# A change to a kernel

A Trainium2 kernel in Tile. Each change is traced through the code before it is run; then its result is given, and at the end why.

## The inputs

From the reference program:

~~~python
D_MODEL = 1024
BATCH = 1
SEQ = 256
DEPTH = 2
D_FF = 2816
NORM_EPS = 1e-6
NSA_HEADS = 8
NSA_KV_HEADS = 2
NSA_GROUP = NSA_HEADS // NSA_KV_HEADS
NSA_HEAD_DIM = 64
CMP_BLOCK = 32
CMP_STRIDE = 16
SEL_BLOCK = 64
SEL_TOPK = 16
WINDOW = 512
Q_BLOCK = 128
ROPE_THETA = 10000.0
FORCE_SCORE = 1e4
SSD_HEADS = 16
SSD_HEAD_DIM = 64
SSD_D_INNER = SSD_HEADS * SSD_HEAD_DIM
SSD_GROUPS = 2
SSD_STATE = 128
SSD_CONV = 4
SSD_CHUNK = 128
SSD_NORM_EPS = 1e-5
RWKV_HEAD_DIM = 64
RWKV_HEADS = D_MODEL // RWKV_HEAD_DIM
DECAY_LORA = 64
AAA_LORA = 64
GATE_LORA = 160
RWKV_GN_EPS = 64e-5
N_EVEN = (DEPTH + 1) // 2
N_ODD = DEPTH // 2
NSA_Q_W = NSA_HEADS * NSA_HEAD_DIM
NSA_KV_W = NSA_KV_HEADS * NSA_HEAD_DIM
SSD_XBC = SSD_D_INNER + 2 * SSD_GROUPS * SSD_STATE
IN_SPLITS = (NSA_Q_W, NSA_KV_W, NSA_KV_W, NSA_KV_W, NSA_KV_W, NSA_KV_W, NSA_KV_W,
             NSA_HEADS * 3, SSD_D_INNER, SSD_XBC, SSD_HEADS)
IN_WIDTH = sum(IN_SPLITS)
MIX_OUT_WIDTH = NSA_Q_W + SSD_D_INNER
~~~

The reference program's inputs, by name, type and shape:

~~~text
x: float32 [1, 256, 1024]
norm_gains: float32 [2, 6, 1024]
ffn1_w_gate: float32 [2, 1024, 2816]
ffn1_w_up: float32 [2, 1024, 2816]
ffn1_w_down: float32 [2, 2816, 1024]
ffn2_w_gate: float32 [2, 1024, 2816]
ffn2_w_up: float32 [2, 1024, 2816]
ffn2_w_down: float32 [2, 2816, 1024]
ab_w_in: float32 [1, 1024, 3880]
a_cmp_pe_k: float32 [1, 32, 64]
a_cmp_w1_k: float32 [1, 2048, 64]
a_cmp_w2_k: float32 [1, 64, 64]
a_cmp_pe_v: float32 [1, 32, 64]
a_cmp_w1_v: float32 [1, 2048, 64]
a_cmp_w2_v: float32 [1, 64, 64]
b_conv_w: float32 [1, 4, 1, 1536]
b_conv_b: float32 [1, 1536]
b_dt_bias: float32 [1, 16]
b_a_log: float32 [1, 16]
b_d_skip: float32 [1, 16]
b_norm_w: float32 [1, 1024]
ab_w_out: float32 [1, 1536, 1024]
c_mu: float32 [1, 6, 1024]
c_w_r: float32 [1, 1024, 1024]
c_w_k: float32 [1, 1024, 1024]
c_w_v: float32 [1, 1024, 1024]
c_w_o: float32 [1, 1024, 1024]
c_w0: float32 [1, 1024]
c_w1: float32 [1, 1024, 64]
c_w2: float32 [1, 64, 1024]
c_a0: float32 [1, 1024]
c_a1: float32 [1, 1024, 64]
c_a2: float32 [1, 64, 1024]
c_g1: float32 [1, 1024, 160]
c_g2: float32 [1, 160, 1024]
c_k_k: float32 [1, 1024]
c_k_a: float32 [1, 1024]
c_r_k: float32 [1, 16, 64]
c_ln_g: float32 [1, 1024]
c_ln_b: float32 [1, 1024]
~~~

## The kernel

This version passes the check below. Parts that the changes do not touch are left out, as marked.

~~~python
from contextlib import ExitStack, contextmanager
import numpy as np
import concourse.bass as bass
import concourse.tile as tile
from concourse import mybir
from concourse._compat import with_exitstack
from concourse.masks import make_identity
F32 = mybir.dt.float32
F32R = mybir.dt.float32r
I32 = mybir.dt.int32
AF = mybir.ActivationFunctionType
ALU = mybir.AluOpType
PSUM = bass.MemoryType.PSUM
P = 128
S = 256
D = 1024
FF = 2816
KD = D // P
NT = S // P
RING = 4
RINGX = 6
# ... lines 22 to 33 left out
def _mix0_units():
    w = ("ab_w_in", 0)
    qc = Q_COLS
    kc, vc, ks, vs, kw, vw, gl, z, xbc, dt = 512, 640, 768, 896, 1024, 1152, 1280, 1304, 2328, 3864
    kv = [(o, o + 128) for o in (kc, ks, kw, vc)]
    gcols = [(gl + 3 * (4 * v + g) + b, gl + 3 * (4 * v + g) + b + 1) for b in range(3) for g in range(4) for v in range(2)]
    rest = [(vs, vs + 128), (vw, vw + 128)] + gcols + [(dt, dt + 16)]
# ... lines 41 to 47 left out
def _weight_units():
    a, b, c, o = _mix0_units()
    sq = lambda n: [((n, 0), k, 1, [(0, D)]) for k in range(KD)]
# ... lines 51 to 63 left out
def _unit_array(inputs, unit):
# ... lines 65 to 67 left out
    src, k0, kt, cols = unit
# ... lines 69 to 74 left out
    return np.concatenate(parts, axis=2)
def _unit_cols(unit):
    if len(unit) == 3:
        return 1, D
    src, k0, kt, cols = unit
    n = len(src) if isinstance(src[0], tuple) else 1
    return kt, n * sum(hi - lo for lo, hi in cols)
class _Trunk:
    def __init__(self, ctx, tc, x, wst, rows, pv, tabs, cw, lw, out):
        self.tc, self.nc = tc, tc.nc
        self.x, self.wst, self.rows, self.out = x, wst, rows, out
        self.pv, self.tabs, self.cw, self.lw = pv, tabs, cw, lw
# ... lines 87 to 90 left out
        self.rings = []
        self.sm = pool("sm", 4)
        self.xp = pool("xp", 4)
        self.ringa = pool("ringa", RING)
        self.ident = self.cp.tile([P, P], F32, name="ident")
# ... lines 96 to 99 left out
    def unit(self, unit):
# ... lines 101 to 106 left out
        ring = self.rings[self.count % len(self.rings)]
# ... lines 108 to 118 left out
    def row(self, i, n=D, tag="grow", bufs=2, pool=None):
        t = (pool or self.wk).tile([P, n], F32, name="grow", tag=tag, bufs=bufs)
        self.nc.sync.dma_start(t, self.rows[i, :n].partition_broadcast(P))
        return t
    def rsqrt(self, ss, n, scale, eps):
        nc = self.nc
        h = self.sm.tile([P, n], F32, name="rs_h", tag=f"rs_h{n}")
        y = self.sm.tile([P, n], F32, name="rs_y", tag=f"rs_y{n}")
        a = self.sm.tile([P, n], F32, name="rs_a", tag=f"rs_a{n}")
        src = ss[0]
        if len(ss) == 2:
            nc.vector.tensor_add(h, ss[0], ss[1])
            src = h
        nc.vector.tensor_scalar(h, src, 0.5 * scale, 0.5 * eps, op0=ALU.mult, op1=ALU.add)
        nc.vector.tensor_scalar(y.bitcast(I32), h.bitcast(I32), -0.5, float(0x5F3759DF - 0x400000 - 0x80000000),
                                op0=ALU.mult, op1=ALU.add)
        for _ in range(3):
            if n == 1:
                nc.vector.scalar_tensor_tensor(a, y, h, y, op0=ALU.mult, op1=ALU.mult)
            else:
                nc.vector.tensor_mul(a, y, y)
# ... lines 140 to 145 stand in the diff
        for i, s in enumerate(src):
            junk = self.wk.tile([P, 512], F32, name="junk", tag="junk", bufs=1)
            nc.scalar.activation(junk, s, AF.Square, accum_out=st[:, i:i + 1])
        return [st[:, 0:1], st[:, 1:2]]
    def prenorm(self, t, grow, kind):
        nc = self.nc
        xs = self.xs[t]
        halves = [slice(512 * h, 512 * h + 512) for h in range(2)]
        stats = lambda: self.rsqrt(self.sumsq([xs[:, sl] for sl in halves]), 1, 1.0 / D, 1e-6)
        r = None if kind == "ffn" else stats()
        if t == 0 and kind == "plain":
            self.hT = self.xp.tile([P, KD, S + 1], F32, name="hT", tag="x8")
            nc.gpsimd.memset(self.hT[:, :, 0:1], 0.0)
        elif t == 0:
            self.xt = [self.xp.tile([P, KD, S], F32R, name=n, tag="x8") for n in ("xth", "xtl")]
        ts = slice(P * t, P * t + P)
        for h, sl in enumerate(halves):
            xn = self.wk.tile([P, 512], F32, name="xn", tag="w2k", bufs=3)
            if kind == "ffn":
                nc.vector.tensor_mul(xn, xs[:, sl], grow[:, sl])
            else:
                nc.vector.scalar_tensor_tensor(xn, xs[:, sl], r, grow[:, sl], op0=ALU.mult, op1=ALU.mult)
            if kind == "plain":
                tp = self.tpp.tile([P, 4, P], F32, name="tp", tag="tp")
# ... lines 170 to 180 left out
        tp = self.tpp.tile([P, 4, P], F32, name="tp", tag="tp")
# ... lines 182 to 199 left out
    def lagged(self, units, work, lag):
        pend = []
        for i, u in enumerate(units):
            w = self.unit(u)
            work(0, i, w)
            pend.append((i, w))
            if len(pend) > lag:
                work(1, *pend.pop(0))
        return lambda: [work(1, *p) for p in pend]
    def ffn(self, units, gpost, xt, last, kind=None, after=None):
        nc, tc = self.nc, self.tc
        st = {}
        hth = {}
        htl = {}
        def chunk_end(t, c, gate, up, n):
# ... lines 215 to 222 left out
            tp = self.tpp.tile([P, 4, P], F32, name="tp", tag="tp")
            for j in range(nj):
                nc.tensor.transpose(tp[:, j, :], sg[:, P * j:P * j + P], self.ident)
            ts = slice(P * t, P * t + P)
            nc.scalar.copy(hth[c][:, :nj, ts], tp[:, :nj, :])
            nc.vector.tensor_sub(htl[c][:, :nj, ts], tp[:, :nj, :], hth[c][:, :nj, ts].bitcast(F32))
        def work(t, i, w):
            wh, wl = w
            xh, xl, _ = xt[t]
            ts = slice(P * t, P * t + P)
            if i < 44:
                c, ph = (i // 8, i % 8) if i < 40 else (5, i - 40)
                m, h = ph // 4, ph % 4
                if h == 0:
                    st[t, m] = self.acc.tile([P, 512], F32, name="acc", tag="acc")
# ... lines 238 to 245 left out
            else:
                ft = i - 44
                if ft == 0:
                    for h in range(2):
                        st[t, "y", h] = self.acc.tile([P, 512], F32, name="acc", tag="acc")
# ... lines 251 to 254 left out
        with self.psum(6, 0), self.ring(RINGX), tc.tile_pool(name="hp", bufs=1, reuse_waits="tile") as hp, self.work_pool():
            if xt is None:
                g = self.row(0)
                xt = [self.prenorm(t, g, "ffn") for t in range(NT)]
            grow_post = self.row(gpost)
            rest = self.lagged(units, work, RING + RINGX - 2)
            return self.finish(lambda t: [st[t, "y", 0], st[t, "y", 1]], rest, grow_post, True, last, kind, after)
    def finish(self, y, rest, grow_post, half, last, kind=None, after=None):
        nc = self.nc
        grow = None if last is None else self.row(last)
        nxt = []
        for t in range(NT):
            if t == 1:
                rest()
            self.postnorm(t, y(t), grow_post, half)
            if last is None:
                nc.sync.dma_start(self.out[P * t:P * t + P, :], self.xs[t])
            else:
                nxt.append(self.prenorm(t, grow, kind))
                if after:
                    after(t)
        return nxt
    def work_pool(self):
        return self.set_pool("wk", self.tc.tile_pool(name="wk", bufs=2, reuse_waits="tile"))
    @contextmanager
    def set_pool(self, name, pool):
        with pool as p:
# ... lines 282 to 292 stand in the diff
    @contextmanager
    def psum(self, acc, fill):
        tc = self.tc
        with tc.tile_pool(name="acc", bufs=acc, space=PSUM, reuse_waits="tile") as self.acc, tc.tile_pool(name="tpp", bufs=2, space=PSUM, reuse_waits="tile") as self.tpp:
            if fill:
                with tc.tile_pool(name="fill", bufs=fill, space=PSUM, reuse_waits="tile") as self.fill:
                    yield
            else:
                yield
    def mix0(self, ph, gpost, xt, last):
        nc, tc = self.nc, self.tc
        f2 = lambda a: a.rearrange("p a b -> p (a b)")
# ... lines 305 to 317 stand in the diff
        tabs = mx.tile([P, 956], F32, name="tabs")
        nc.sync.dma_start(tabs, self.tabs[:, 0:956])
        pv = mx.tile([P, 108], F32, name="pv")
        nc.sync.dma_start(pv, self.pv[:, 0:108])
        small = mx.tile([P, 32], F32, name="small")
        nc.sync.dma_start(small, self.rows[12, :32].partition_broadcast(P))
        rope = lambda t, k: tabs[:, 192 * t + 96 * k:192 * t + 96 * k + 96]
# ... lines 325 to 341 stand in the diff
            v = src.rearrange("p (h c d) -> p h c d", c=2, d=32)
            cb = tb[:, None, 0:32].to_broadcast([P, 2 * n, 32])
            r = b4([64 * n], "rp")
            nc.vector.tensor_mul(dst.rearrange("p (h d) -> p h d", d=32), src.rearrange("p (h d) -> p h d", d=32), cb)
            rv = r.rearrange("p (h c d) -> p h c d", c=2, d=32)
            for c in range(2):
                nc.vector.tensor_mul(rv[:, :, c, :], v[:, :, 1 - c, :],
                                     tb[:, None, 32 + 32 * c:64 + 32 * c].to_broadcast([P, n, 32]))
            nc.vector.tensor_add(dst, dst, r)
        def qkv_end(t, c, a):
            ts = slice(P * t, P * t + P)
            if c == 0:
                q = b4([512], "q")
                do_rope(t, 0, a, 8, q)
                tp = tpt()
                for j in range(4):
                    nc.tensor.transpose(tp[:, j, :], q[:, P * j:P * j + P], self.ident)
                nc.scalar.copy(qT[:, :, ts], tp)
            elif c == 1:
                k = b4([384], "k")
                do_rope(t, 1, a[:, 0:384], 6, k)
                d = b4([4, 2, 64], "d")
# ... lines 364 to 369 left out
                for j in range(4):
                    nc.tensor.transpose(tp[:, j, :], d[:, j].rearrange("p a b -> p (a b)"), self.ident)
                nc.scalar.copy(cst[0:64, :, ts], tp[0:64])
                if t == 0:
                    nc.scalar.copy(cst[64:128, :, 0:127], tp[64:128, :, 1:128])
                else:
                    nc.scalar.copy(cst[64:128, :, 127:255], tp[64:128])
                tp = tpt()
                for j in range(2):
                    nc.tensor.transpose(tp[:, j, :], k[:, P * (j + 1):P * (j + 2)], self.ident)
                for v in range(2):
                    vs = slice(64 * v, 64 * v + 64)
                    nc.scalar.copy(kTz[vs, v, :, ts], tp[vs, 0:2, :])
            else:
                nc.scalar.copy(vtok[:, t, :], a[:, 0:256])
                nc.scalar.copy(gl[:, t, :], a[:, 256:280])
                nc.vector.tensor_add(dtr[:, t, :], a[:, 280:296], small[:, 0:16])
        def work_a(t, i, w):
            wh, wl = w
            xh, xl, _ = xt[t]
            c, h = i // 4, i % 4
            n = wh.shape[2]
            if h == 0:
                st[t] = acc()
            for k in range(2):
                kk = 2 * h + k
# ... lines 396 to 407 stand in the diff
            a = self.fill.tile([P, S], F32, name="fill", tag="fill")
# ... lines 409 to 430 stand in the diff
            nc.gpsimd.memset(kcz, 0.0)
            for s in range(2):
                hid_ps = acc()[0:64]
                w1 = cwp[:, 1024 * s:1024 * s + 1024].rearrange("p (j e) -> p j e", e=64)
                for j in range(16):
                    r = cst[:, 2 * s:2 * s + 2, 2 * j:2 * j + 225:16]
# ... lines 437 to 446 stand in the diff
                        nc.tensor.matmul(ps[64 * v:64 * v + 64, 0:15], w2[0:64], hid[0:64, v, :], start=True, stop=True)
                    else:
                        for i in range(v, 4, 2):
                            nc.tensor.matmul(ps[32 * i:32 * i + 15, 64 * v:64 * v + 64], hid[64:128, v, :], w2[64:128],
                                             start=True, stop=True)
                for v in range(2):
                    if s == 0:
                        nc.vector.tensor_copy(kcz[64 * v:64 * v + 64, v, :], ps[64 * v:64 * v + 64, 0:15])
# ... lines 455 to 490 stand in the diff
                sv = [s[:, i, :] for i in range(4)]
            else:
                sv = []
                for v in range(2):
                    s = acc((2, S))
                    nc.tensor.matmul(s, qT[:, g, ts], kTz[:, v], start=True, stop=True)
                    sv += [s[:, b, :] for b in range(2)]
            pr = b4([4, ns], "pr")
            sm = self.sm.tile([P, 4, 4], F32, name="s4", tag="s4")
            for i in range(4):
                nc.vector.tensor_tensor_reduce(pr[:, i, :], sv[i], cmask[:, 256 - ns:256], 1.0, -3e38,
                                               op0=ALU.add, op1=ALU.max, accum_out=sm[:, 0, i:i + 1])
            nc.vector.tensor_scalar(sm[:, 1, :], sm[:, 0, :], -1.0, None, op0=ALU.mult)
            for i in range(4):
                nc.scalar.activation(pr[:, i, :], pr[:, i, :], AF.Exp, bias=sm[:, 1, i:i + 1], accum_out=sm[:, 2, i:i + 1])
            nc.vector.reciprocal(sm[:, 3, :], sm[:, 2, :])
# ... lines 507 to 513 stand in the diff
                tp = tpt()
                for i in range(4):
                    nc.tensor.transpose(tp[:, i, :], prf[:, P * (4 * h + i):P * (4 * h + i) + P], self.ident)
                (nc.vector.tensor_copy if h else nc.scalar.copy)(pT[:, 4 * h:4 * h + 4, :], tp)
            op = acc()
            for v in range(2):
                vs = slice(64 * v, 64 * v + 64)
                for b in range(2):
                    for blk in range(nb):
# ... lines 523 to 593 stand in the diff
                                 dst_[:, 8 * g:8 * g + 8, None].to_broadcast([P, 8, 64]))
# ... lines 595 to 664 stand in the diff
    def mix(self, i, t, tmp):
        nc = self.nc
        X = self.xp.tile([P, 2, KD, P], F32R, name="mix", tag="x8")
        for hf in range(2):
            m = tmp([4, P], "mixt")
            for k in range(4):
                kk = 4 * hf + k
                nc.scalar.activation(m[:, k, :], self.hT[:, kk, 1 + P * t:1 + P * t + P], AF.Copy, scale=self.mu[:, 1, 8 * i + kk:8 * i + kk + 1])
            for k in range(4):
                kk = 4 * hf + k
                nc.vector.scalar_tensor_tensor(m[:, k, :], self.hT[:, kk, P * t:P * t + P], self.mu[:, 0, 8 * i + kk:8 * i + kk + 1], m[:, k, :],
                                               op0=ALU.mult, op1=ALU.add)
            ks = slice(4 * hf, 4 * hf + 4)
            nc.scalar.copy(X[:, 0, ks], m)
            nc.vector.tensor_sub(X[:, 1, ks], m, X[:, 0, ks].bitcast(F32))
        return X
    def mix1_start(self, t):
        self.mixk[t] = self.mix(2, t, lambda s, n: self.wk.tile([P] + s, F32, name=n, tag="w2k", bufs=3))
    def tscale(self, src, dst, scale):
        nc = self.nc
        for h in range(2):
            tp = self.tpp.tile([P, 4, P], F32, name="tp", tag="tp")
            for j in range(4):
                nc.tensor.transpose(tp[:, j, :], src[:, 512 * h + P * j:512 * h + P * j + P], self.ident)
            nc.vector.tensor_mul(dst[:, 4 * h:4 * h + 4, :], tp, scale[:, 4 * h:4 * h + 4, :])
    def mix1(self, ph, gpost, last):
# ... lines 691 to 695 left out
        f2 = lambda a: a.rearrange("p a b -> p (a b)")
        keep = ExitStack()
        keep.enter_context(self.psum(6, 0))
        self.rings = [self.ringa]
        kp = keep.enter_context(tc.tile_pool(name="kp", bufs=1, reuse_waits="tile"))
        slot = lambda shape, name: kp.tile([P] + shape, F32, name=name, tag="s", bufs=SLOTS)
        srow = lambda i: self.row(i, pool=kp, tag="s", bufs=SLOTS)
        acc = lambda shape=(512,): self.acc.tile([P] + list(shape), F32, name="acc", tag="acc")
# ... lines 704 to 715 left out
        mp = r1.enter_context(tc.tile_pool(name="mp", bufs=1, reuse_waits="tile"))
# ... lines 717 to 721 left out
        def proj_a(name, i, evac, first=None):
            st = {}
            X = first or {}
# ... lines 725 to 747 left out
        for j, i in enumerate((1, 4)):
            for t in range(NT):
                X = self.mix(i, t, mt)
# ... lines 751 to 759 left out
        for t in range(NT):
# ... lines 761 to 782 left out
            kk, sq = slot([D], "kk"), slot([D], "sq")
# ... lines 784 to 855 left out
        for t in range(NT):
            X = self.mix(5, t, mt)
# ... lines 858 to 863 left out
            tp = self.tpp.tile([P, 4, P], F32, name="tp", tag="tp")
# ... lines 865 to 879 left out
        cw = r2.enter_context(tc.tile_pool(name="cw", bufs=2, reuse_waits="tile"))
        big = lambda name: self.xp.tile([P, 4, 4, P], F32, name=name, tag="x8")
        oTh, oTl = [self.xp.tile([P, KD, S], F32R, name=n, tag="x8") for n in ("oTh", "oTl")]
# ... lines 883 to 911 left out
        for src, d in ((gaT[0], gtk), (beT[0], btk)):
            for h in range(2):
                tp = self.tpp.tile([P, 4, P], F32, name="tp", tag="tp")
# ... lines 915 to 917 left out
        def quarter(c, half):
# ... lines 919 to 933 left out
            xp = acc()
# ... lines 935 to 945 left out
            yp = acc()
# ... lines 947 to 952 left out
            if c == 0:
# ... lines 954 to 959 left out
                ms = slice(4 * half, 4 * half + 4)
# ... lines 961 to 965 left out
            sq = cw.tile([P, 512], F32, name="sq", tag="sq", bufs=1)
# ... lines 967 to 979 left out
        with self.psum(6, 0), self.ring(RINGX), self.work_pool():
            st = {}
            grow_post = self.row(gpost)
            def work_o(t, i, w):
# ... lines 984 to 989 left out
            rest = self.lagged(ph["m1o"], work_o, RING + RINGX - 2)
            return self.finish(lambda t: st[t], rest, grow_post, False, last, "ffn")
    def run(self):
# ... lines 993 to 1000 left out
        ph = _weight_units()
# ... lines 1002 to 1010 left out
def _arrays(inputs):
# ... lines 1012 to 1018 left out
    pv = np.concatenate([
# ... lines 1020 to 1026 left out
    ], axis=1)
# ... lines 1028 to 1035 left out
def _tables():
# ... lines 1037 to 1043 left out
        for scale in (f(0.125), f(1)):
# ... lines 1045 to 1049 left out
    smask = np.where(low.T, f(0), neg)
    triu = low.T.astype(f)
    cm = [(16 * np.arange(15)[None, :] + 31 <= (i + P * t)[:, None]) for t in range(NT)]
    cadd = [np.where(m, f(0), neg) for m in cm]
    cmul = [m.astype(f) for m in cm]
# ... lines 1055 to 1078 left out
~~~

## The check

Each version is built for the chip and then run in the instruction-level simulator with its race detector on. The run must end, and the outputs must be finite and agree with the reference within bounds. A version can fail by a data race, a semaphore race, a deadlock, NaN or inf, wrong values, a read of memory that it has not written, or a refusal by the build. The simulator fills memory that was never written with NaN and refuses most reads of bytes that still belong to an earlier tile. Tile gives a tile its slot at its first write; tiles of one tag take their slots in the order in which the code first writes them, while other ready work may be reordered; a deadlock over slots is found when the kernel is built. The race detector takes semaphore waits and drains, with what follows from them, as order. Queue order serves between TensorE's matmuls and transposes, except in the row-tile case below; on another engine it does not order a compute instruction's write after an earlier compute instruction's read, whatever the distance. It also counts as data races, when nothing orders them, two engines on one PSUM bank and 32-partition quadrant, reads included; two matmuls from different row tiles of one tiling mode into one bank and quadrant; and two Pool instructions in which different Q7 cores both read or both write the same 16 partitions, the cores being counted from each operand's start partition. A wait on an engine's compute instruction covers its earlier compute instructions. Most reads of SBUF or PSUM bytes last written under another tensor's name are refused, padding included.

## Change 1, to the kernel above

~~~diff
--- before.py
+++ after.py
@@ -140,6 +140,9 @@
                 nc.vector.tensor_mul(a, a, h)
             nc.vector.scalar_tensor_tensor(y, a, -1.5, y, op0=ALU.add, op1=ALU.mult)
         return y
+    def sigmoid(self, dst, src):
+        self.nc.scalar.activation(dst, src, AF.Tanh, scale=0.5)
+        self.nc.scalar.activation(dst, dst, AF.Copy, scale=0.5, bias=0.5)
     def sumsq(self, src):
         nc = self.nc
         st = self.sm.tile([P, 2], F32, name="st", tag="st")
@@ -282,11 +285,11 @@
             setattr(self, name, p)
             yield
     @contextmanager
-    def ring(self, extra):
+    def ring(self, extra, **kw):
         with ExitStack() as es:
             self.rings = [self.ringa]
             if extra:
-                b = es.enter_context(self.tc.tile_pool(name="ringb", bufs=extra, reuse_waits="tile"))
+                b = es.enter_context(self.tc.tile_pool(name="ringb", bufs=extra, reuse_waits="tile", **kw))
                 self.rings = [self.ringa, b] * RING + [b] * (extra - RING)
             yield
             self.rings = [self.ringa]
@@ -305,13 +308,11 @@
         f3 = lambda a: a.rearrange("p a b c -> p (a b c)")
         es = ExitStack()
         es.enter_context(self.psum(4, 2))
-        self.rings = [self.ringa]
-        mx = es.enter_context(tc.tile_pool(name="mx", bufs=1, reuse_waits="tile"))
-        tmp = ExitStack()
-        mw = tmp.enter_context(tc.tile_pool(name="mw", bufs=2, reuse_waits="tile"))
-        b4 = lambda shape, name: mw.tile([P] + shape, F32, name=name, tag="b4", bufs=5)
-        t2 = lambda shape, name: mw.tile([P] + shape, F32, name=name, tag="t2", bufs=4)
-        t1 = lambda shape, name: mw.tile([P] + shape, F32, name=name, tag="t1", bufs=4)
+        pool = lambda stack, name, **kw: stack.enter_context(tc.tile_pool(name=name, bufs=1, reuse_waits="tile", **kw))
+        mx = pool(es, "mx")
+        sa = ExitStack()
+        ma = pool(sa, "ma", side="right")
+        b4 = lambda shape, name: ma.tile([P] + shape, F32, name=name, tag="b4", bufs=6)
         acc = lambda shape=(512,): self.acc.tile([P] + list(shape), F32, name="acc", tag="acc")
         tpt = lambda: self.tpp.tile([P, 4, P], F32, name="tp", tag="tp")
         st = {}
@@ -325,17 +326,23 @@
         o = 384
         cmask, smask, triu = tabs[:, o:o + 256], tabs[:, o + 256:o + 384], tabs[:, o + 384:o + 512]
         o += 512
-        cadd = [tabs[:, o + 15 * t:o + 15 * t + 15] for t in range(NT)]
-        cmul = [tabs[:, o + 30 + 15 * t:o + 45 + 15 * t] for t in range(NT)]
-        convw = pv[:, 0:48].rearrange("p (m i) -> p m i", i=4)
-        convb, dskip, normw = pv[:, 48:60], pv[:, 60:68], pv[:, 68:76]
+        cadd = tabs[:, o:o + 30].rearrange("p (t c) -> p t c", t=NT)
+        cmul = tabs[:, o + 30:o + 60].rearrange("p (t c) -> p t c", t=NT)
+        conv = mx.tile([P, 60], F32, name="conv")
+        nc.vector.tensor_scalar(conv, pv[:, 0:60], 0.5, None, op0=ALU.mult)
+        convw, convb = conv[:, 0:48].rearrange("p (m i) -> p m i", i=4), conv[:, 48:60]
+        dskip, normw = pv[:, 60:68], pv[:, 68:76]
         pe = [pv[:, 76:92], pv[:, 92:108]]
-        qT = mx.tile([P, 4, S], F32, name="qT")
-        kTz = mx.tile([P, 2, 2, S], F32, name="kTz")
-        vtok = mx.tile([P, NT, 256], F32, name="vtok")
-        cst = mx.tile([P, 4, S], F32, name="cst")
+        identr = mx.tile([P, P], F32R, name="identr")
+        nc.vector.tensor_copy(identr, self.ident)
+        smaskr = mx.tile([P, P], F32R, name="smaskr")
+        nc.vector.tensor_copy(smaskr, smask)
         gl = mx.tile([P, NT, 24], F32, name="gl")
         dtr = mx.tile([P, NT, 16], F32, name="dtr")
+        qT = ma.tile([P, 4, S], F32, name="qT")
+        kTz = ma.tile([P, 2, 2, S], F32, name="kTz")
+        vtok = ma.tile([P, NT, 256], F32, name="vtok")
+        cst = ma.tile([P, 4, S], F32, name="cst")
         nc.gpsimd.memset(kTz, 0.0)
         def do_rope(t, k, src, n, dst):
             tb = rope(t, k)
@@ -396,12 +403,13 @@
                 self.mm3(st[t][:, :n], xh[:, kk, :], xl[:, kk, :], wh[:, k, :], wl[:, k, :], kk == 0, kk == 7)
             if h == 3:
                 qkv_end(t, c, st[t])
-        self.lagged(ph["m0a"], work_a, RING - 1)()
-        oTh = mx.tile([P, 4, S], F32R, name="oTh")
-        oTl = mx.tile([P, 4, S], F32R, name="oTl")
-        xsT = mx.tile([P, 8, S], F32, name="xsT")
-        bcT = mx.tile([P, 4, S], F32, name="bcT")
-        zsT = mx.tile([P, 8, S], F32, name="zsT")
+        with self.ring(RINGX):
+            self.lagged(ph["m0a"], work_a, RING + RINGX - 2)()
+        mb = pool(es, "mb")
+        oTh = mb.tile([P, 4, S], F32R, name="oTh")
+        oTl = mb.tile([P, 4, S], F32R, name="oTl")
+        xsT = mb.tile([P, 8, S], F32, name="xsT")
+        bcT = mb.tile([P, 4, S], F32, name="bcT")
         xh2, xl2 = self.xt
         def proj_b(unit):
             wh, wl = self.unit(unit)
@@ -409,22 +417,27 @@
             for k in range(8):
                 self.mm3(a, wh[:, k, :], wl[:, k, :], xh2[:, k, :], xl2[:, k, :], k == 0, k == 7)
             return a
-        def do_xbc(i, unit):
-            a = proj_b(unit)
+        def do_xbc(i):
+            a = proj_b(ph["m0x"][i])
             m = [8, 9, 10, 11, 0, 1, 2, 3, 4, 5, 6, 7][i]
-            xp = mw.tile([P, S + 3], F32, name="xp", tag="xpad")
-            nc.gpsimd.memset(xp[:, 0:3], 0.0)
-            nc.scalar.copy(xp[:, 3:], a)
             c = xsT[:, m, :] if m < 8 else bcT[:, m - 8, :]
-            nc.vector.tensor_scalar(c, xp[:, 0:S], convw[:, m, 0:1], convb[:, m:m + 1], op0=ALU.mult, op1=ALU.add)
-            for i in range(1, 4):
-                nc.vector.scalar_tensor_tensor(c, xp[:, i:i + S], convw[:, m, i:i + 1], c, op0=ALU.mult, op1=ALU.add)
-        cwp = mx.tile([P, 2048 + 64], F32, name="cwp", tag="xd8")
+            nc.scalar.activation(c, a, AF.Identity, scale=convw[:, m, 3:4], bias=convb[:, m:m + 1])
+            for d in range(1, 4):
+                nc.vector.scalar_tensor_tensor(c[:, d:], a[:, 0:S - d], convw[:, m, 3 - d:4 - d], c[:, d:], op0=ALU.mult, op1=ALU.add)
+            th = mx.tile([P, S], F32, name="th", tag="th", bufs=2)
+            nc.scalar.activation(th, c, AF.Tanh)
+            nc.vector.scalar_tensor_tensor(c, th, 1.0, c, op0=ALU.add, op1=ALU.mult)
+        def do_z(i):
+            a = proj_b(ph["m0z"][i])
+            th = mx.tile([P, S], F32, name="th", tag="th", bufs=2)
+            nc.scalar.activation(th, a, AF.Tanh, scale=0.5)
+            nc.vector.scalar_tensor_tensor(zsT[:, i, :], th, 1.0, a, op0=ALU.add, op1=ALU.mult)
+        cwp = ma.tile([P, 2048 + 64], F32, name="cwp")
         nc.sync.dma_start(cwp, self.cw)
-        kcz = mx.tile([P, 2, 15], F32, name="kcz")
-        vrep = mx.tile([P, 4, 64], F32, name="vrep")
-        gates = mx.tile([P, NT, 24], F32, name="gates")
-        nc.scalar.activation(gates, gl, AF.Sigmoid)
+        kcz = ma.tile([P, 2, 15], F32, name="kcz")
+        vrep = ma.tile([P, 4, 64], F32, name="vrep")
+        gates = ma.tile([P, NT, 24], F32, name="gates")
+        self.sigmoid(gates, gl)
         def compress():
             w2 = cwp[:, 2048:2112]
             nc.gpsimd.memset(vrep, 0.0)
@@ -437,10 +450,15 @@
                     nc.tensor.matmul(hid_ps[:, 0:30], w1[:, j, :], r, start=j == 0, stop=j == 15)
                 for j in range(16):
                     nc.tensor.matmul(hid_ps[:, 32:33], w1[:, j, :], pe[s][:, j:j + 1], start=j == 0, stop=j == 15)
-                bias = self.sm.tile([64, 1], F32, name="cb", tag="cb")
-                nc.vector.tensor_copy(bias, hid_ps[:, 32:33])
-                hid = t1([2, 15], "hid")
-                nc.scalar.activation(f2(hid)[64 * s:64 * s + 64], hid_ps[:, 0:30], AF.Silu, bias=bias)
+                bias = self.sm.tile([64, 2], F32, name="cb", tag="cb")
+                nc.vector.tensor_copy(bias[:, 0:1], hid_ps[:, 32:33])
+                nc.vector.tensor_scalar(bias[:, 1:2], bias[:, 0:1], 0.5, None, op0=ALU.mult)
+                hid = ma.tile([P, 2, 15], F32, name="hid", tag="hid", bufs=2)
+                hv = f2(hid)[64 * s:64 * s + 64]
+                ht = ma.tile([64, 2, 30], F32, name="ht", tag="ht", bufs=2)
+                nc.scalar.activation(ht[:, 0, :], hid_ps[:, 0:30], AF.Tanh, scale=0.5, bias=bias[:, 1:2])
+                nc.scalar.activation(ht[:, 1, :], hid_ps[:, 0:30], AF.Identity, scale=0.5, bias=bias[:, 1:2])
+                nc.vector.scalar_tensor_tensor(hv, ht[:, 0, :], 1.0, ht[:, 1, :], op0=ALU.add, op1=ALU.mult)
                 ps = acc()
                 for v in range(2):
                     if s == 0:
@@ -455,36 +473,36 @@
                     else:
                         for i in range(v, 4, 2):
                             nc.vector.tensor_copy(vrep[32 * i:32 * i + 15, i, :], ps[32 * i:32 * i + 15, 64 * v:64 * v + 64])
-        compress()
-        def attend_cmp(t):
-            ts = slice(P * t, P * t + P)
-            pc = t1([8, 32], "pc")
+        pcT = [ma.tile([P, 2, P], F32, name=f"pcT{t}") for t in range(NT)]
+        def attend_cmp():
+            pc = ma.tile([P, NT, 8, 32], F32, name="pc")
             nc.gpsimd.memset(pc, 0.0)
-            sc = acc((4, 2, 16))
-            for g in range(4):
-                nc.tensor.matmul(sc[:, g, :, 0:15], qT[:, g, ts], kcz, start=True, stop=True)
-            sb = t1([8, 15], "scb")
-            c8 = self.sm.tile([P, 4, 8], F32, name="c8", tag="c8")
-            nc.vector.tensor_add(sb, sc.rearrange("p g v c -> p (g v) c")[:, :, 0:15], cadd[t][:, None, :].to_broadcast([P, 8, 15]))
-            nc.vector.tensor_reduce(c8[:, 0, :], sb, axis=mybir.AxisListType.X, op=ALU.max)
-            nc.vector.tensor_sub(sb, sb, c8[:, 0, :, None].to_broadcast([P, 8, 15]))
+            sc = acc((NT, 8, 16))
+            for t in range(NT):
+                for g in range(4):
+                    nc.tensor.matmul(sc[:, t, 2 * g:2 * g + 2, 0:15], qT[:, g, P * t:P * t + P], kcz, start=True, stop=True)
+            sb = ma.tile([P, NT, 8, 15], F32, name="scb")
+            sh = [P, NT, 8, 15]
+            c8 = self.sm.tile([P, 4, NT, 8], F32, name="c8", tag="c8")
+            nc.vector.tensor_add(sb, sc[:, :, :, 0:15], cadd[:, :, None, :].to_broadcast(sh))
+            nc.vector.tensor_reduce(c8[:, 0], sb, axis=mybir.AxisListType.X, op=ALU.max)
+            nc.vector.tensor_sub(sb, sb, c8[:, 0, :, :, None].to_broadcast(sh))
             nc.scalar.activation(sb, sb, AF.Exp)
-            nc.vector.tensor_mul(sb, sb, cmul[t][:, None, :].to_broadcast([P, 8, 15]))
-            nc.vector.tensor_reduce(c8[:, 1, :], sb, axis=mybir.AxisListType.X, op=ALU.add)
-            nc.vector.tensor_scalar(c8[:, 1, :], c8[:, 1, :], 1e-30, None, op0=ALU.max)
-            nc.vector.reciprocal(c8[:, 2, :], c8[:, 1, :])
-            nc.vector.tensor_mul(c8[:, 3, :], c8[:, 2, :], gates[:, t, 0:8])
-            nc.vector.tensor_mul(pc[:, :, 0:15], sb, c8[:, 3, :, None].to_broadcast([P, 8, 15]))
-            pcT = mx.tile([P, 2, P], F32, name="pcT", tag="pcT", bufs=2)
+            nc.vector.tensor_mul(sb, sb, cmul[:, :, None, :].to_broadcast(sh))
+            nc.vector.tensor_reduce(c8[:, 1], sb, axis=mybir.AxisListType.X, op=ALU.add)
+            nc.vector.tensor_scalar(c8[:, 1], c8[:, 1], 1e-30, None, op0=ALU.max)
+            nc.vector.reciprocal(c8[:, 2], c8[:, 1])
+            nc.vector.tensor_mul(c8[:, 3], c8[:, 2], gates[:, :, 0:8])
+            nc.vector.tensor_mul(pc[:, :, :, 0:15], sb, c8[:, 3, :, :, None].to_broadcast(sh))
             tp = tpt()
-            for h in range(2):
-                nc.tensor.transpose(tp[:, h, :], f2(pc[:, 4 * h:4 * h + 4, :]), self.ident)
-            nc.scalar.copy(pcT, tp[:, 0:2, :])
-            return pcT
-        def attend(t, g, pcT):
+            for t in range(NT):
+                for h in range(2):
+                    nc.tensor.transpose(tp[:, 2 * t + h, :], pc[:, t, 4 * h:4 * h + 4, :].rearrange("p a b -> p (a b)"), self.ident)
+            for t in range(NT):
+                nc.scalar.copy(pcT[t], tp[:, 2 * t:2 * t + 2, :])
+        def scores(t, g):
             ts = slice(P * t, P * t + P)
             ns = P * (t + 1)
-            nb = t + 1
             if t == 0:
                 s = acc((4, P))
                 nc.tensor.matmul(s.rearrange("p (v b) n -> p v b n", v=2), qT[:, g, ts], kTz[:, :, :, 0:P], start=True, stop=True)
@@ -507,7 +525,14 @@
             gv = gates[:, t, 8:24].rearrange("p (b j) -> p j b", b=2)[:, 2 * g:2 * g + 2, :]
             nc.vector.tensor_mul(sm[:, 3, :].rearrange("p (v b) -> p v b", v=2), sm[:, 3, :].rearrange("p (v b) -> p v b", v=2), gv)
             for i in range(4):
-                nc.vector.tensor_scalar(pr[:, i, :], pr[:, i, :], sm[:, 3, i:i + 1], None, op0=ALU.mult)
+                if i % 2:
+                    nc.scalar.activation(pr[:, i, :], pr[:, i, :], AF.Copy, scale=sm[:, 3, i:i + 1])
+                else:
+                    nc.vector.tensor_scalar(pr[:, i, :], pr[:, i, :], sm[:, 3, i:i + 1], None, op0=ALU.mult)
+            return pr
+        def values(t, g, pr):
+            ts = slice(P * t, P * t + P)
+            nb = t + 1
             pT = b4([4 * nb, P], "pT")
             prf = f2(pr)
             for h in range(nb):
@@ -523,71 +548,83 @@
                         nc.tensor.matmul(op[vs, 0:P], vtok[:, blk, P * b + 64 * v:P * b + 64 * v + 64],
                                          pT[:, (2 * v + b) * nb + blk, :], start=b + blk == 0, stop=False)
                 j = 2 * g + v
-                nc.tensor.matmul(op[vs, 0:P], vrep[:, j % 4, :], pcT[:, j // 4, :], start=False, stop=True)
+                nc.tensor.matmul(op[vs, 0:P], vrep[:, j % 4, :], pcT[t][:, j // 4, :], start=False, stop=True)
             nc.scalar.copy(oTh[:, g, ts], op[:, 0:P])
             nc.vector.tensor_sub(oTl[:, g, ts], op[:, 0:P], oTh[:, g, ts].bitcast(F32))
-        pcT = [attend_cmp(t) for t in range(NT)]
-        for t in range(NT):
-            for g in range(4):
-                attend(t, g, pcT[t])
-        for i, u in enumerate(ph["m0x"]):
-            do_xbc(i, u)
-        nc.scalar.activation(bcT, bcT, AF.Silu)
-        for h in range(2):
-            nc.scalar.activation(xsT[:, 4 * h:4 * h + 4, :], xsT[:, 4 * h:4 * h + 4, :], AF.Silu)
         dt = mx.tile([P, NT, 16], F32, name="dt")
         da = mx.tile([P, NT, 16], F32, name="da")
         aexp = mx.tile([P, 16], F32, name="aexp")
         e, s1, s2, pl = [mx.tile([P, NT, 16], F32, name=f"sp{i}") for i in range(4)]
-        nc.scalar.activation(aexp, small[:, 16:32], AF.Exp)
-        nc.vector.scalar_tensor_tensor(f2(e), f2(dtr), -1.0, f2(dtr), op0=ALU.mult, op1=ALU.max)
-        nc.scalar.activation(e, e, AF.Exp, scale=-1.0)
-        nc.vector.tensor_scalar(s1, e, 2.0, None, op0=ALU.add)
-        nc.vector.reciprocal(s1, s1)
-        nc.vector.tensor_mul(s1, s1, e)
-        nc.vector.tensor_mul(s2, s1, s1)
-        nc.vector.tensor_scalar(pl, s2, 1.0 / 17, 1.0 / 15, op0=ALU.mult, op1=ALU.add)
-        for n in (13, 11, 9, 7, 5, 3, 1):
-            nc.vector.tensor_mul(pl, pl, s2)
-            nc.vector.tensor_scalar(pl, pl, 1.0 / n, None, op0=ALU.add)
-        nc.vector.scalar_tensor_tensor(f2(pl), f2(pl), 2.0, f2(s1), op0=ALU.mult, op1=ALU.mult)
-        nc.vector.scalar_tensor_tensor(f2(dt), f2(dtr), 0.0, f2(pl), op0=ALU.max, op1=ALU.add)
-        nc.vector.scalar_tensor_tensor(da, dt, -1.0, aexp[:, None, :].to_broadcast([P, NT, 16]), op0=ALU.mult, op1=ALU.mult)
         ones = mx.tile([P, P], F32, name="ones")
-        nc.gpsimd.memset(ones, 1.0)
         nacs = mx.tile([P, NT, 16], F32, name="nacs")
-        ps = acc()
-        for c in range(NT):
-            nc.tensor.matmul(ps[:, 16 * c:16 * c + 16], triu, da[:, c, :], start=True, stop=True)
-        nc.tensor.matmul(ps[:, 32:48], ones, da[:, 0, :], start=True, stop=True)
-        nc.vector.tensor_scalar(f2(nacs), ps[:, 0:32], -1.0, None, op0=ALU.mult)
         dst_ = mx.tile([P, 16], F32, name="dstate")
-        nc.vector.tensor_add(dst_, ps[:, 32:48], nacs[:, 0, :])
-        nc.scalar.activation(dst_, dst_, AF.Exp)
-        cbT = mx.tile([P, NT, 2, P], F32, name="cbT")
-        ps = acc()
-        for c in range(NT):
-            cs = slice(P * c, P * c + P)
+        def steps():
+            nc.scalar.activation(aexp, small[:, 16:32], AF.Exp)
+            nc.vector.scalar_tensor_tensor(f2(e), f2(dtr), -1.0, f2(dtr), op0=ALU.mult, op1=ALU.max)
+            nc.scalar.activation(e, e, AF.Exp, scale=-1.0)
+            nc.vector.tensor_scalar(s1, e, 2.0, None, op0=ALU.add)
+            nc.vector.reciprocal(s1, s1)
+            nc.vector.tensor_mul(s1, s1, e)
+            nc.vector.tensor_mul(s2, s1, s1)
+            nc.vector.tensor_scalar(pl, s2, 1.0 / 17, 1.0 / 15, op0=ALU.mult, op1=ALU.add)
+            for n in (13, 11, 9, 7, 5, 3, 1):
+                nc.vector.tensor_mul(pl, pl, s2)
+                nc.vector.tensor_scalar(pl, pl, 1.0 / n, None, op0=ALU.add)
+            nc.vector.scalar_tensor_tensor(f2(pl), f2(pl), 2.0, f2(s1), op0=ALU.mult, op1=ALU.mult)
+            nc.vector.scalar_tensor_tensor(f2(dt), f2(dtr), 0.0, f2(pl), op0=ALU.max, op1=ALU.add)
+            nc.vector.scalar_tensor_tensor(da, dt, -1.0, aexp[:, None, :].to_broadcast([P, NT, 16]), op0=ALU.mult, op1=ALU.mult)
+            nc.gpsimd.memset(ones, 1.0)
+            ps = acc()
+            for c in range(NT):
+                nc.tensor.matmul(ps[:, 16 * c:16 * c + 16], triu, da[:, c, :], start=True, stop=True)
+            nc.tensor.matmul(ps[:, 32:48], ones, da[:, 0, :], start=True, stop=True)
+            nc.vector.tensor_scalar(f2(nacs), ps[:, 0:32], -1.0, None, op0=ALU.mult)
+            nc.vector.tensor_add(dst_, ps[:, 32:48], nacs[:, 0, :])
+            nc.scalar.activation(dst_, dst_, AF.Exp)
+        compress()
+        attend_cmp()
+        items = [(t, g) for t in range(NT) for g in range(4)]
+        probs = {}
+        for n in range(12):
+            if n < 8:
+                probs[n] = scores(*items[n])
+            if n == 3:
+                steps()
+            if 2 <= n < 10:
+                values(*items[n - 2], probs.pop(n - 2))
+            do_xbc(n)
+        sa.close()
+        sb = ExitStack()
+        ms = pool(sb, "ms", side="right")
+        t2 = lambda shape, name: ms.tile([P] + shape, F32, name=name, tag="t2", bufs=4)
+        t3 = lambda shape, name: ms.tile([P] + shape, F32, name=name, tag="t3", bufs=4)
+        es.enter_context(self.ring(RINGX - 1))
+        zsT = ms.tile([P, 8, S], F32, name="zsT")
+        cbT = ms.tile([P, NT, 2, P], F32, name="cbT")
+        xd = ms.tile([P, NT, D], F32, name="xd")
+        stT = ms.tile([P, D], F32, name="stT")
+        btok = ms.tile([P, 2, P], F32, name="btok")
+        def states():
+            ps = acc()
+            for c in range(NT):
+                cs = slice(P * c, P * c + P)
+                for g in range(2):
+                    o = P * (2 * c + g)
+                    nc.tensor.matmul(ps[:, o:o + P], bcT[:, g, cs], bcT[:, 2 + g, cs], start=True, stop=True)
+            nc.scalar.copy(f3(cbT), ps)
+            tp = tpt()
             for g in range(2):
-                o = P * (2 * c + g)
-                nc.tensor.matmul(ps[:, o:o + P], bcT[:, g, cs], bcT[:, 2 + g, cs], start=True, stop=True)
-        nc.scalar.copy(f3(cbT), ps)
-        btok = mx.tile([P, 2, P], F32, name="btok")
-        tp = tpt()
-        for g in range(2):
-            nc.tensor.transpose(tp[:, g, :], bcT[:, g, 0:P], self.ident)
-        nc.scalar.copy(btok, tp[:, 0:2, :])
-        xd = mx.tile([P, NT, D], F32, name="xd", tag="xd8")
-        for c in range(NT):
-            for h in range(2):
-                tp = tpt()
-                for j in range(4):
-                    nc.tensor.transpose(tp[:, j, :], xsT[:, 4 * h + j, P * c:P * c + P], self.ident)
-                nc.vector.tensor_mul(xd[:, c, 512 * h:512 * h + 512].rearrange("p (a b) -> p a b", b=64),
-                                     tp.rearrange("p a (b c) -> p (a b) c", c=64),
-                                     dt[:, c, 8 * h:8 * h + 8, None].to_broadcast([P, 8, 64]))
-        stT = mx.tile([P, D], F32, name="stT")
-        for g in range(2):
+                nc.tensor.transpose(tp[:, g, :], bcT[:, g, 0:P], self.ident)
+            nc.scalar.copy(btok, tp[:, 0:2, :])
+            for c in range(NT):
+                for h in range(2):
+                    tp = tpt()
+                    for j in range(4):
+                        nc.tensor.transpose(tp[:, j, :], xsT[:, 4 * h + j, P * c:P * c + P], self.ident)
+                    nc.vector.tensor_mul(xd[:, c, 512 * h:512 * h + 512].rearrange("p (a b) -> p a b", b=64),
+                                         tp.rearrange("p a (b c) -> p (a b) c", c=64),
+                                         dt[:, c, 8 * h:8 * h + 8, None].to_broadcast([P, 8, 64]))
+        def carry(g):
             xdd = t2([512], "xdd")
             nc.vector.tensor_mul(xdd.rearrange("p (a b) -> p a b", b=64),
                                  xd[:, 0, 512 * g:512 * g + 512].rearrange("p (a b) -> p a b", b=64),
@@ -595,70 +632,97 @@
             ps = acc()
             nc.tensor.matmul(ps, btok[:, g, :], xdd, start=True, stop=True)
             nc.scalar.copy(stT[:, 512 * g:512 * g + 512], ps)
-        for i, u in enumerate(ph["m0z"]):
-            nc.scalar.copy(zsT[:, i, :], proj_b(u))
-            if i % 4 == 3:
-                nc.scalar.activation(zsT[:, i - 3:i + 1, :], zsT[:, i - 3:i + 1, :], AF.Silu)
         yth, ytl = [self.xp.tile([P, KD, S], F32R, name=n, tag="x8") for n in ("yth", "ytl")]
-        for c in range(NT):
+        def decays(c, g, hq):
             cs = slice(P * c, P * c + P)
-            for g in range(2):
-                yp = acc((4, P))
-                for hq in range(2):
-                    h0 = 8 * g + 4 * hq
-                    ab = acc((4, P))
-                    for i in range(4):
-                        h = h0 + i
-                        nc.tensor.matmul(ab[:, i, :], da[:, c, h:h + 1].to_broadcast([P, P]), triu, start=True, stop=True)
-                    seg = t2([4, P], "seg")
-                    for i in range(4):
-                        nc.vector.scalar_tensor_tensor(seg[:, i, :], ab[:, i, :], nacs[:, c, h0 + i:h0 + i + 1], smask,
-                                                       op0=ALU.add, op1=ALU.min)
-                    nc.scalar.activation(seg, seg, AF.Exp)
-                    nc.vector.tensor_mul(seg, seg, cbT[:, c, g, None, :].to_broadcast([P, 4, P]))
-                    if c == 1:
-                        ca = t2([4, P], "ca")
-                        nc.scalar.activation(ca, ab, AF.Exp)
-                        nc.vector.tensor_mul(ca, ca, bcT[:, 2 + g, None, cs].to_broadcast([P, 4, P]))
-                    for i in range(4):
-                        h = h0 + i
-                        o = yp[64 * (i % 2):64 * (i % 2) + 64, 2 * hq + i // 2, :]
-                        nc.tensor.matmul(o, xd[:, c, 64 * h:64 * h + 64], seg[:, i, :], start=True, stop=c == 0)
-                        if c == 1:
-                            nc.tensor.matmul(o, stT[:, 64 * h:64 * h + 64], ca[:, i, :], start=False, stop=True)
-                y = b4([4, P], "y")
-                for m in range(4):
-                    nc.vector.scalar_tensor_tensor(y[:, m, :], xsT[:, 4 * g + m, cs], dskip[:, 4 * g + m:4 * g + m + 1], yp[:, m, :],
-                                                   op0=ALU.mult, op1=ALU.add)
-                nc.vector.tensor_mul(y, y, zsT[:, 4 * g:4 * g + 4, cs])
-                sq = b4([4, P], "sq")
-                nc.scalar.activation(sq, y, AF.Square)
-                mp = acc()
-                for m in range(4):
-                    nc.tensor.matmul(mp[:, 0:1], sq[:, m, :], ones[:, 0:1], start=m == 0, stop=m == 3)
-                r = self.rsqrt([mp[:, 0:1]], 1, 1.0 / 512, 1e-5)
-                dg = t1([P], "dg")
-                nc.vector.tensor_scalar(dg, self.ident, r, None, op0=ALU.mult)
-                rb = acc()
-                nc.tensor.matmul(rb[:, 0:P], ones, dg, start=True, stop=True)
-                for m in range(4):
-                    nc.vector.scalar_tensor_tensor(y[:, m, :], y[:, m, :], normw[:, 4 * g + m:4 * g + m + 1], rb[:, 0:P],
-                                                   op0=ALU.mult, op1=ALU.mult)
-                nc.scalar.copy(yth[:, 4 * g:4 * g + 4, cs], y)
-                nc.vector.tensor_sub(ytl[:, 4 * g:4 * g + 4, cs], y, yth[:, 4 * g:4 * g + 4, cs].bitcast(F32))
+            h0 = 8 * g + 4 * hq
+            ab = acc((4, P))
+            da4 = [da[:, c, h:h + 1].to_broadcast([P, P]) for h in range(h0, h0 + 4)]
+            seg = t2([4, P], "seg")
+            ca = None
+            if c == 0:
+                nc.tensor.matmul(ab, identr, smaskr[:, None, :].to_broadcast([P, 4, P]), start=True, stop=False)
+                for i in range(4):
+                    nc.tensor.matmul(ab[:, i, :], da4[i], triu, start=False, stop=i == 3)
+                for i in range(4):
+                    nc.scalar.activation(seg[:, i, :], ab[:, i, :], AF.Exp, bias=nacs[:, c, h0 + i:h0 + i + 1])
+            else:
+                for i in range(4):
+                    nc.tensor.matmul(ab[:, i, :], da4[i], triu, start=True, stop=True)
+                for i in range(4):
+                    nc.vector.scalar_tensor_tensor(seg[:, i, :], ab[:, i, :], nacs[:, c, h0 + i:h0 + i + 1], smask,
+                                                   op0=ALU.add, op1=ALU.min)
+                nc.scalar.activation(seg, seg, AF.Exp)
+                ca = t2([4, P], "ca")
+                nc.scalar.activation(ca, ab, AF.Exp)
+                nc.vector.tensor_mul(ca, ca, bcT[:, 2 + g, None, cs].to_broadcast([P, 4, P]))
+            nc.vector.tensor_mul(seg, seg, cbT[:, c, g, None, :].to_broadcast([P, 4, P]))
+            return seg, ca
+        def outputs(c, g, hq, yp, seg, ca):
+            for i in range(4):
+                h = 8 * g + 4 * hq + i
+                o = yp[64 * (i % 2):64 * (i % 2) + 64, 2 * hq + i // 2, :]
+                nc.tensor.matmul(o, xd[:, c, 64 * h:64 * h + 64], seg[:, i, :], start=True, stop=c == 0)
+                if c == 1:
+                    nc.tensor.matmul(o, stT[:, 64 * h:64 * h + 64], ca[:, i, :], start=False, stop=True)
+        def gated(c, g, yp):
+            cs = slice(P * c, P * c + P)
+            y = t3([4, P], "y")
+            for m in range(4):
+                nc.vector.scalar_tensor_tensor(y[:, m, :], xsT[:, 4 * g + m, cs], dskip[:, 4 * g + m:4 * g + m + 1], yp[:, m, :],
+                                               op0=ALU.mult, op1=ALU.add)
+            nc.vector.tensor_mul(y, y, zsT[:, 4 * g:4 * g + 4, cs])
+            sq = t3([4, P], "sq")
+            nc.scalar.activation(sq, y, AF.Square)
+            mr = acc()
+            for m in range(4):
+                nc.tensor.matmul(mr[:, P:P + 1], sq[:, m, :], ones[:, 0:1], start=m == 0, stop=m == 3)
+            return y, mr
+        def normed(c, g, y, mr):
+            cs = slice(P * c, P * c + P)
+            r = self.rsqrt([mr[:, P:P + 1]], 1, 1.0 / 512, 4e-5)
+            dg = ms.tile([P, P], F32, name="dg", tag="dg", bufs=2)
+            nc.vector.tensor_scalar(dg, self.ident, r, None, op0=ALU.mult)
+            nc.tensor.matmul(mr[:, 0:P], ones, dg, start=True, stop=True)
+            for m in range(4):
+                nc.vector.scalar_tensor_tensor(y[:, m, :], y[:, m, :], normw[:, 4 * g + m:4 * g + m + 1], mr[:, 0:P],
+                                               op0=ALU.mult, op1=ALU.mult)
+            nc.scalar.copy(yth[:, 4 * g:4 * g + 4, cs], y)
+            nc.vector.tensor_sub(ytl[:, 4 * g:4 * g + 4, cs], y, yth[:, 4 * g:4 * g + 4, cs].bitcast(F32))
+        states()
+        steps8 = [(c, g, hq) for c in range(NT) for g in range(2) for hq in range(2)]
+        dec, yps, gat = {}, {}, {}
+        for n in range(12):
+            if n < 8:
+                dec[n] = decays(*steps8[n])
+            if n < 4:
+                do_z(2 * n)
+                do_z(2 * n + 1)
+            if n in (1, 2):
+                carry(n - 1)
+            if 1 <= n < 9:
+                c, g, hq = steps8[n - 1]
+                if hq == 0:
+                    yps[c, g] = acc((4, P))
+                outputs(c, g, hq, yps[c, g], *dec.pop(n - 1))
+                if hq == 1:
+                    gat[c, g] = gated(c, g, yps[c, g])
+            if n >= 4 and n % 2 == 0 and n < 12:
+                c, g, _ = steps8[n - 4]
+                normed(c, g, *gat[c, g])
         def work_o(t, i, w):
             wh, wl = w
             ts = slice(P * t, P * t + P)
             if i == 0:
-                st[t] = [acc() for h in range(2)]
+                st[t] = [acc() if t else self.fill.tile([P, 512], F32, name="fill", tag="fill") for h in range(2)]
             xh, xl = (oTh[:, i, ts], oTl[:, i, ts]) if i < 4 else (yth[:, i - 4, ts], ytl[:, i - 4, ts])
             for h in range(2):
                 hs = slice(512 * h, 512 * h + 512)
                 self.mm3(st[t][h], xh, xl, wh[:, 0, hs], wl[:, 0, hs], i == 0, i == 11)
-        tmp.close()
+        sb.close()
         with self.work_pool():
             grow_post = self.row(gpost)
-            rest = self.lagged(ph["m0o"], work_o, RING - 1)
+            rest = self.lagged(ph["m0o"], work_o, RING + RINGX - 3)
             r = self.finish(lambda t: st[t], rest, grow_post, False, last, "ffn")
         es.close()
         return r
~~~

### Trace

1. Hunks in order.
- `sigmoid`: a Tanh activation, then Copy with scale and bias 0.5.
- `ring(extra, **kw)`: passes keywords to `ringb`.
- mix0 pools: `mx` left, `ma` with `side="right"`, `b4` with 6 slots; `t1`, `t2` and `mw` go.
- Constants: `cadd`/`cmul` become 3-D views; `conv` halves `pv[:, 0:60]`; `identr` and `smaskr` are F32R; `qT`, `kTz`, `vtok`, `cst` move to `ma`.
- Projection a runs under `ring(RINGX)` with lag 8; `mb` then holds `oTh`, `oTl`, `xsT`, `bcT`.
- `do_xbc` loses its padded tile; `do_z` is new; `compress` uses Tanh instead of Silu.
- `attend_cmp` covers both `t`; `attend` splits into `scores` and `values`; `steps` is wrapped; a 12-trip loop interleaves them.
- `ms` on the right, `ring(RINGX - 1)`, then `states`, `carry`, `decays`, `outputs`, `gated`, `normed` and a second 12-trip loop.
- `work_o`: t=0 sums in `fill`; lag RING+RINGX-3.

2. Pool nesting. Left stack: `mx`, then `ringb` inside a `with` that ends, then `mb`, then `ringb` again on `es`, then `wk`. Right stack: `ma` until `sa.close()`, then `ms` until `sb.close()`. `es.close()` unwinds `ringb`, `mb`, `mx`, PSUM. Each side is last-in first-out. Does anything read `ma` after it closes? `gates`, `vtok`, `pcT`, `vrep`, `qT` are last used by `values` at n=9. `gl`, `dtr`, `dt`, `da`, `nacs`, `ones` are in `mx`. Closed.

3. Rings. `[self.ringa, b] * RING + [b] * (extra - RING)` has period 10 (4 a, 6 b) for 6 and 9 (4 a, 5 b) for 5. `lagged` holds lag+1 units before a pop: 9 for lag 8, 8 for lag 7. Both fit, whatever the starting `count`, since any full period holds the same mix. Projection a has 3 chunks of 4 units: t=1 starts at i=8, so two accumulators are live. Between the two rings, `self.rings` is `[ringa]` and each `do_xbc` consumes its unit at once.

4. Space. Printed shapes put the `ma` tiles near 53 KiB, `mb` 20 KiB, `ms` 40 KiB, `mx` about 10 KiB. With 8 KiB units inferred from `wh`/`wl` uses, `ringb` is 48 or 40 KiB, `ringa` 32, `x8` about 32, `xs` 8. On these terms the peaks are near 185 KiB, against the roughly 208 usable that the Trainium skill's SBUF page gives. Constants in left-out lines prevent an exact total, but the gap exceeds 5 KiB on the visible terms.

5. `do_xbc`. `c` starts as `a*w3 + b`, halved; trip d adds `a[:, 0:S - d]` times `w[3-d]` into `c[:, d:]`. The old form used x[s+i-3]*w[i], so i=3-d agrees and the left edge gets zeros implicitly. `tanh(c)` is tanh(conv/2); `(th+1)*c` is silu(conv). One PSUM input per Vector instruction, which the PSUM page allows. `th` has two slots and each is used up in its trip.

6. `do_z` yields 2·silu(z), since `a` is not halved. Is the factor 2 lost? `y` doubles, the mean square quadruples, and `rsqrt(..., 1.0 / 512, 4e-5)` quadruples epsilon from 1e-5, so the normalised `y` is unchanged.

7. `compress`. `bias[:, 1:2]` is half the bias; `ht` holds tanh((x+b)/2) and (x+b)/2, so the product is silu. Both SBUF inputs start at partition 0, hence no unequal-quadrant pair; for s=1 only the output starts at 64, which the Vector page treats as a hold. The s=1 matmul reads `hid[64:128]`, just written; s=0 reads `hid[0:64]`.

8. `attend_cmp`. `sc[:, t, 2 * g:2 * g + 2, 0:15]` gives head 2g+v as before; column 15 is never read. `sc` takes 256 fp32 of its bank; each start=True clears bits but not data, and no group stays open. `cadd[:, :, None, :]` has three free dims, within the 3-D patterns named for tensor_tensor. `pc` is wholly memset, so the four transposes read written bytes; `pcT0` and `pcT1` are separately named, as `sp0` to `sp3` were.

9. First loop. At trip n: `pr` for n, n-1, n-2 are live, plus one `pT`: 4 of 6 `b4` slots. PSUM: t=1 scores hold two accumulators, then one `op`; `steps` adds one at n=3. At most four are needed. n=0: scores only. n=5: scores (1,1), values (0,3). n=9: values (1,3) only. `do_xbc` uses `fill`. `compress()` and `attend_cmp()` come before `values`, so `vrep` and `pcT` are written.

10. Second loop, slots. `t2`: at n=5 `seg4`, `ca4` are unread by `outputs` while `seg5`, `ca5` are written: four live, four slots. At n=6 `seg4`/`ca4` are already consumed by `outputs` at n=5. `xdd` at n=1 meets `seg0`, `seg1`: three. `t3`: at n=4 `y` of (0,0) lives with the new `y` and `sq`: three of four.

11. `acc` in that loop. At n=4: `ab4`, `yp` of (0,1), `mr` of (0,0) are live when `mr` of (0,1) is wanted. Suspicion: would that wait for `mr` of (0,0), which only `normed`, later in the same trip, finishes? The count is at most four even if all coexist, and Tile takes slots from a free pool; `ab4` is also freed by its reads in `decays`. No cycle.

12. Order of readiness. `gated(0,0)` at n=2 reads `zsT[0:4]`; z0 to z5 are done by then. `gated(0,1)` at n=4 reads z4 to z7, done at n=3. `outputs` for c=1 begins at n=5; `carry` ran at n=1, 2. `normed` runs at n=4, 6, 8, 10 for steps8[0], [2], [4], [6], all four pairs, each after its `gated` at n=2, 4, 6, 8.

13. `mr` sharing. The sum lies in column 128; `normed` then writes columns 0 to 127 with start=True. The PSUM page says this clears bits of the bank, not data, and `rsqrt` read the column before `dg` existed. Closed by that dependency.

14. `decays`, c=0. `matmul(ab, identr, smaskr..., start=True, stop=False)` writes all 512 columns, setting the bits; four fp32 matmuls with start=False add to their slices. Nothing with start=True enters the bank meanwhile. Then Exp with bias `nacs`. For unmasked entries the mask is 0, as with the old min; masked ones become neg plus a modest sum, so exp is 0. Could 0 times neg give NaN? The value of `neg` is on a left-out line; but the first 31 rows of `cadd` are all neg and passing code subtracts their maximum, so neg is finite. Rounding to F32R could matter only near the largest float, which is not visible. Operands are both F32R, written by tensor_copy.

15. `work_o`. `fill` has two bank-padded slots; the earlier `a` tiles are released by `do_z`, so two 512-column sums fit; t=1 takes two `acc`. `yth`/`ytl` and the old `xt` make four `x8` slots, and the next `xt` waits on `proj_b`, which has finished.

16. Weighing. No step found a fault. The riskiest new access is the mask matmul accumulating into `ab`; it closes with `start=True` over the whole bank and start=False after. The remaining doubt is in space and the unseen `neg`. The forecast is a pass.

Verdict before the run: it passes the check (chance of passing: 82 in 100).

### Result

The version passed the check.

## Why change 1 passed

A near version read memory that it had not written, or went out of bounds:

~~~text
RuntimeError: Attempt to read data for sbuf tensor zsT_2954 (id: 446) accessed memory that's potentially conflicting with
  - pT_2679 (line 315, id: 423)
~~~

From that version to this one:

~~~diff
--- before.py
+++ after.py
@@ -696,5 +696,7 @@
             if n < 8:
                 dec[n] = decays(*steps8[n])
-                do_z(n)
+            if n < 4:
+                do_z(2 * n)
+                do_z(2 * n + 1)
             if n in (1, 2):
                 carry(n - 1)
~~~

The easiest place to break is the read `zsT[:, 4 * g:4 * g + 4, cs]` in `gated`. Trip n=2 runs outputs for steps8[1] = (0, 0, 1); there hq == 1, so `gated(0, 0)` reads zsT[0:4]. Trip n=4 runs steps8[3], and `gated(0, 1)` reads zsT[4:8].

`do_z(2 * n)` and `do_z(2 * n + 1)` under `if n < 4` stand earlier in each trip. By the read at n=2, z0 to z5 are written; z6 and z7 follow at n=3, before the read at n=4. Every slice has its writer ahead of its reader in the code.

The near version ran `do_z(n)`. At n=2 only z0 to z2 exist, so slice 3 is read one trip before its write; at n=4 slices 5 to 7 would also be missing (not run). A write that the code places after a read cannot supply that read.

`zsT` lives in `ms`, opened with `side="right"` after `sa.close()` released `ma`, on the same side, where `b4` held `pT`. The unwritten slice therefore still carries bytes of `pT`, the pair that the message names. The blamed read is likely that of `gated(0, 0)`, as the message gives no slice. The rule comes from the check and the message; the ordering comes from the code.

On a chip. No chip run of this version is shown, and a pass in the simulator leaves that open.

The trace in hindsight. The forecast was right. Step 12 decided it: z0 to z5 precede the read at n=2, and z4 to z7 are complete after n=3, before the read at n=4. Recounting the printed loops gives the same, and it is what the near version lacks. Step 2 has one false detail: `gates` and `qT` are read by `scores`, last at n=7, and not by `values`; its conclusion that nothing reads `ma` after `sa.close()` stands. Step 4 rested on unit sizes inferred from uses whose loader is left out, and step 14 on `neg`, whose definition is left out. The passing result settles both doubts for the build and the simulator, and the slot counts of steps 10 and 11 too. Step 16 named the mask matmul as riskiest; the near version broke at the access of step 12.

To carry over. When a producer loop is interleaved with its consumers, tabulate per trip which slices are written before each multi-slice read; one slice per trip is too slow for a reader that takes four at n=2. Where the buffer sits in a pool that replaces a closed one, and an old tile last wrote those bytes, a missing slice shows as the old tile's bytes.
